# A change to a kernel

A Trainium2 kernel in raw Bass. Each change is traced through the code before it is run; then its result is given, and at the end why.

## The inputs

From the reference program:

~~~python
D_MODEL = 1024
BATCH = 1
SEQ = 512
DEPTH = 1
CHUNK = 64
GMLP_BLOCK = 128
GMLP_GROUPS = 4
GMLP_WIDTH = D_MODEL
GMLP_GROUP_DIM = GMLP_WIDTH // GMLP_GROUPS
SB_HEADS = 16
SB_HEAD_DIM = 64
SB_WIDTH = SB_HEADS * SB_HEAD_DIM
SB_QBLOCK = 128
D_FF = 2816
N_BRANCHES = 2
D_IN = 2 * GMLP_WIDTH + 3 * SB_WIDTH + N_BRANCHES * D_MODEL
EPS = 1e-6
HEAD_DIM = 64
N_SWA_HEADS = 8
N_SWA_KV = 2
WINDOW = 128
BLOCK = 128
N_DSA_HEADS = 4
N_IDX_HEADS = 4
IDX_DIM = 64
TOPK_MAX = 256
N_MEM_HEADS = 4
MEM_LEN = 256
N_BRANCH = 3
D_FF_2 = 4 * D_MODEL
ROPE_THETA = 10000.0
SWA_WIDTH = N_SWA_HEADS * HEAD_DIM
SWA_KV_WIDTH = N_SWA_KV * HEAD_DIM
DSA_WIDTH = N_DSA_HEADS * HEAD_DIM
MEM_WIDTH = N_MEM_HEADS * HEAD_DIM
IN_SPLITS = (SWA_WIDTH, SWA_KV_WIDTH, SWA_KV_WIDTH,
             DSA_WIDTH, HEAD_DIM, HEAD_DIM,
             N_IDX_HEADS * IDX_DIM, IDX_DIM, N_IDX_HEADS,
             MEM_WIDTH, N_BRANCH * D_MODEL)
D_IN_2 = sum(IN_SPLITS)
_drawn_inputs = setup_inputs
def setup_inputs(seed=0):
    out = dict(first_inputs(seed))
    for name, value in second_inputs(seed + 1).items():
        if name != "x":
            out[name + "_2"] = value
    return out
def setup_inputs(seed=0):
    import zlib
    import numpy as np
    out = dict(_drawn_inputs(seed))
    spreads = {}
    factors = {'b_gate': 4.069,
     'gmlp_ln_g': 3.45,
     'gmlp_ln_b': 3.111,
     'g_mix_2': 4.772,
     'b_gate_2': 28.043,
     'sinks_2': 64.0,
     'g_mem_2': 8.0,
     'g_mlp_2': 8.763,
     'g_final_2': 8.246}
    for name, (base, spread) in spreads.items():
        noise = np.random.default_rng([zlib.crc32(name.encode()), seed]).standard_normal(out[name].shape)
        drawn = base * np.exp(spread * noise) if base else spread * noise
        out[name] = __import__('jax').numpy.asarray(drawn.astype(out[name].dtype))
    for name, factor in factors.items():
        out[name] = (out[name] * factor).astype(out[name].dtype)
    return out
~~~

## The kernel

This version passes the check below. Parts that the changes do not touch are left out, as marked.

~~~python
from contextlib import ExitStack
import concourse.bass as bass
from concourse import mybir
from concourse.alu_op_type import AluOpType as ALU
ACT = mybir.ActivationFunctionType
AX = mybir.AxisListType
F32 = mybir.dt.float32
FR = mybir.dt.float32r
I32 = mybir.dt.int32
P = 128
BANK = 512
HD = 64
EPS = 1e-6
SCALE = HD ** -0.5
MASKED = -1e30
OUT_OF_REACH = -1e37
TAKEN = -3e38
ROUND = 1.5 * 2.0 ** 23
TWO_PI = (6.28125, 1.9350051879882812e-03, 3.0199159819567e-07)
PI = 3.1415925
CREDIT = ("pv_done", "wT_copied", "o_copied")
class Tally:
    def __init__(self):
        self.steps, self.i, self.per = dict.fromkeys(CREDIT, 1), None, {}
    def now(self, key, add=0):
        per = self.per.get(key, 0)
        return self.i * per + (self.steps.get(key, 0) + add) if per else self.steps.get(key, 0) + add
    def next(self, key, by=1):
        assert self.i is None or key in self.per, key
        self.steps[key] = self.steps.get(key, 0) + by
        return self.now(key)
    def unit(self):
        u = self.next("unit") - 1
        c, per = self.steps["unit"] - 1, self.per.get("unit", 0)
        assert per % 2 == 0
        landed = self.i * (16 * per) + 32 * (c // 2 + 1) if per else 32 * (c // 2 + 1)
        return u, c % 2, landed
    def loop(self, eng, turns, **per):
        return _Loop(self, eng, turns, per)
class _Loop:
    def __init__(self, tally, eng, turns, per):
        self.t, self.turns, self.per = tally, turns, per
        self.ctx = eng.Fori(0, turns)
    def __enter__(self):
        self.t.i, self.t.per = self.ctx.__enter__(), self.per
        self.before = dict(self.t.steps)
        return self.t.i
    def __exit__(self, *a):
        t = self.t
        if a[0] is None:
            made = {k: n - self.before.get(k, 0) for k, n in t.steps.items()}
            assert {k: n for k, n in made.items() if n} == self.per, (made, self.per)
            for k, n in self.per.items():
                t.steps[k] = self.before.get(k, 0) + n * self.turns
        t.i, t.per = None, {}
        return self.ctx.__exit__(*a)
def build(nc, A, out):
    D, S = A["x"].shape[2], A["x"].shape[1]
    KT, TT = D // P, S // P
    M_LEN = A["mem_2"].shape[1]
    PCOLS = 1732
    V_S, K_D, V_D, Q_I, K_I, W_I, Q_M = 640, 1024, 1088, 1152, 1408, 1472, 1476
    KDUP = PCOLS
    TILE_COLS = [0, 128, 256, 384, 768, 896, Q_I, Q_I + 128, Q_M, Q_M + 128] + [KDUP + P * j for j in range(4)]
    QS, QD, QI, QM, KS, KD, KI = 0, 4, 6, 8, 10, 12, 13
    ROWS = [("ff1_norm", 8), ("mix_norm", 8), ("ff2_norm", 8), ("g_mix_2", 8), ("g_mem_2", 8),
            ("g_mlp_2", 8), ("b_gate", 16), ("b_gate_2", 24)]
    COL = {name: sum(r for _, r in ROWS[:j]) for j, (name, _) in enumerate(ROWS)}
    NCOLS = sum(r for _, r in ROWS)
    HALVES_FF2, HALVES_MLP = 70, 138
    OB = [P * b * (b + 1) // 2 for b in range(TT)]
    ctx = ExitStack()
    with ctx:
        def sb(name, shape, dt=F32):
            return ctx.enter_context(nc.sbuf_tensor(name, shape, dt))
        def sem(name):
            return ctx.enter_context(nc.semaphore(name))
# ... lines 78 to 88 left out
        before = wsT[:, 0, :]
# ... lines 90 to 93 left out
        SS, VAR, REC, ROOT, NEW, R = (stat[:, 4 * j:4 * j + 4] for j in range(6))
# ... lines 95 to 99 left out
        def layout(gap, *tensors):
            with ExitStack() as c:
                if gap:
                    c.enter_context(nc.sbuf_tensor("gap_" + tensors[0][0], [P, gap], F32))
                return [c.enter_context(nc.sbuf_tensor(n, s, d)) for n, s, d in tensors]
# ... lines 105 to 125 left out
        o_hi, o_lo = layout(4 * T16, ("o_hi", [P, 8, S], FR), ("o_lo", [P, 8, S], FR))
        gates2, merged2 = layout(0, ("gates2", [P, 24, S], F32), ("merged2", [P, KT, S], F32))
        m2_hi, m2_lo = layout(0, ("m2_hi", [P, KT, S], FR), ("m2_lo", [P, KT, S], FR))
        flat = tmp[:, :, :, :].rearrange("p a b c -> p (a b c)")
        ang, turns, r_sin, r_cos, sin_t, cos_t, misc = (trig[:, j, :] for j in range(7))
        freq, pos_f = misc[:, 0:32], misc[:, 32:36]
        ps = ctx.enter_context(nc.psum_tensor("ps", [P, 8, BANK], F32))
# ... lines 133 to 139 left out
        half_ready = sem("half_ready")
        half_freed = sem("half_freed")
        prod_ready = sem("prod_ready")
        acthi_ready = sem("acthi_ready")
        operand_ready = sem("operand_ready")
        made = sem("made")
        masks_made = sem("masks_made")
        cols_tr = sem("cols_tr")
        cols_ready = sem("cols_ready")
        sq_ready = sem("sq_ready")
        var_ready = sem("var_ready")
        root_ready = sem("root_ready")
        xn_ready = sem("xn_ready")
        xn_used = sem("xn_used")
        out_ready = sem("out_ready")
        dve_step = sem("dve_step")
        vg_copied = sem("vg_copied")
        ln_ready = sem("ln_ready")
        mix_ready = sem("mix_ready")
        mix_copied = sem("mix_copied")
        pair_ready = sem("pair_ready")
        z_ready = sem("z_ready")
        sig_ready = sem("sig_ready")
        masked_ready = sem("masked_ready")
        w_ready = sem("w_ready")
        wT_ready = sem("wT_ready")
        wT_copied = sem("wT_copied")
        pv_done = sem("pv_done")
        o_copied = sem("o_copied")
        trig_ready = sem("trig_ready")
        sin_ready = sem("sin_ready")
        rope_ready = sem("rope_ready")
        tr_ready = sem("tr_ready")
        tr_copied = sem("tr_copied")
        z_freed = sem("z_freed")
        iscore_ready = sem("iscore_ready")
        causal_ready = sem("causal_ready")
        logit_ready = sem("logit_ready")
        exp_ready = sem("exp_ready")
        prob_ready = sem("prob_ready")
        pT_ready = sem("pT_ready")
        pT_copied = sem("pT_copied")
        o_ready = sem("o_ready")
        stored = sem("stored")
        def kpn(name):
            return A[name][0].rearrange("(k p) n -> p k n", p=P)
        JOBS = []
        for b in range(TT):
            if b:
                JOBS += [("index", b, c, P * (b + 1)) for c in range(2)]
            JOBS += [("window", b, c, P * min(b + 1, 2)) for c in range(2)]
            JOBS += [("chosen", b, c, P * (b + 1)) for c in range(2)] + [("memory", b, 0, M_LEN)]
        SLABS = [(4 * c if kind == "index" else 1) for kind, _, c, _ in JOBS]
        DONE = [sum(SLABS[:j]) for j in range(len(JOBS) + 1)]
        GROUPS_BETWEEN = DONE[-1] // 8
        assert DONE[-1] == 32
        def heads_of(kind, c):
            if kind in ("chosen", "index"):
                return [(2 * c + e, BANK * e) for e in range(2)]
            return [(4 * c + g, BANK * (g % 2) + 256 * (g // 2)) for g in range(4)]
        block = ctx.enter_context(nc.Block())
        @block.sync
        def _(sp):
            n = Tally()
            def unit(parts):
                u, slot, _ = n.unit()
                if n.i is not None or u >= 2:
                    sp.wait_ge(lo_ready, u - 1)
                for dst, src in parts(raw[:, slot]):
                    sp.dma_start(dst, src).then_inc(raw_ready[slot], 16)
            def slabs(w, k0, m, c0, width=BANK):
                a = (m + 1) // 2
                unit(lambda r: [(r[:, 0:a, 0:width], w[:, k0:k0 + a, bass.ds(c0, width)]),
                                (r[:, a:m, 0:width], w[:, k0 + a:k0 + m, bass.ds(c0, width)])])
            def gate_up(name, c0):
                gate, up = kpn(name + "_w_gate"), kpn(name + "_w_up")
                for k0 in (0, 4):
                    unit(lambda r: [(r[:, :, 0:256], gate[:, k0:k0 + 4, bass.ds(c0, 256)]),
                                    (r[:, :, 256:512], up[:, k0:k0 + 4, bass.ds(c0, 256)])])
            def groups(name, turns, c0, width=BANK, k0=0, kt=KT):
                w = kpn(name)
                with n.loop(sp, turns, unit=kt // 4) as i:
                    for k in range(k0, k0 + kt, 4):
                        slabs(w, k, 4, i * width + c0, width)
            def ffn(name, first):
                down = kpn(name + "_w_down")
                if first:
                    gate_up(name, 0)
                with n.loop(sp, 8 - first, unit=2) as i:
                    gate_up(name, i * 256 + 256 * first)
                groups(name + "_w_down", 2, 0, kt=16)
                with n.loop(sp, 3, unit=2) as i:
                    gate_up(name, i * 256 + 2048)
                with n.loop(sp, 2, unit=2) as i:
                    for k0 in (16, 19):
                        slabs(down, k0, 3, i * BANK)
            for t in range(TT):
                sp.dma_start(x[:, t, :], A["x"][0, t * P:(t + 1) * P, :]).then_inc(x_in, 16)
            ffn("ff1", 1)
            groups("w_in", 2, 1024)
            groups("w_in", 4, 2048)
            groups("w_in", 2, 4096)
            groups("w_in", 2, 0)
            groups("w_in", 2, 5120)
            groups("w_branch_a", 2, 0)
            groups("w_in", 2, 6144)
            groups("w_branch_b", 2, 0)
            groups("w_out", 2, 0)
# ... lines 248 to 266 left out
        def _(pool):
# ... lines 268 to 276 left out
            for e in range(2):
                for c in range(2):
                    pool.dma_start(snk[:, 4 * c + 2 * e:4 * c + 2 * e + 2],
                                   A["sinks_2"][0].rearrange("(c a e) -> e c a", c=2, e=2)[e, c].partition_broadcast(P),
                                   allow_slow_non_contiguous=True).then_inc(const_in, 16)
            pool.dma_start(pos_i[:], A["positions_2"][0].rearrange("(t p) -> p t", p=P),
                           allow_slow_non_contiguous=True).then_inc(const_in, 16)
            pool.memset(ident[:], 0.0).then_inc(made, 1)
            pool.memset(ones_row[:], 1.0).then_inc(made, 1)
# ... lines 286 to 334 left out
        def _(pe):
            n = Tally()
            def three(out_, w, a, weights_first, first, last):
                (wh, wl), (ah, al) = w, a
                for j, (p, q) in enumerate(((wh, ah), (wh, al), (wl, ah))):
                    lhs, rhs = (p, q) if weights_first else (q, p)
                    mm = pe.matmul(out_, lhs, rhs, start=first and j == 0, stop=last and j == 2)
                return mm
            def group(act, units, weights_first, width=BANK, first_group=False, operands=()):
                k, kt = 0, sum(units)
                for j, m in enumerate(units):
                    u, slot, _ = n.unit()
                    pe.wait_ge(lo_ready, u + 1)
                    if operands:
                        pe.wait_ge(operand_ready, operands[j])
                    for s in range(m):
                        for b in range(4):
                            if k == 0 and b in (0, 2) and not first_group:
                                pe.wait_ge(half_freed, n.now("half_freed", -1 if b == 0 else 0))
                            wc = slice(b * P, (b + 1) * P) if weights_first else slice(0, width)
                            ac = slice(0, S) if weights_first else slice(b * P, (b + 1) * P)
                            mm = three(ps[:, b, 0:S if weights_first else width],
                                       (w_hi[:, slot, s, wc], w_lo[:, slot, s, wc]),
                                       (act[0][:, k, ac], act[1][:, k, ac]), weights_first, k == 0, k == kt - 1)
                            if k == kt - 1 and b in (1, 3):
                                mm.then_inc(half_ready, 1)
                        k += 1
                    if j < len(units) - 1:
                        mm.then_inc(weights_used, 1)
                n.next("half_freed", 2)
            def groups(turns, act, units, weights_first, width=BANK, new=()):
                operands = fresh(*new)
                with n.loop(pe, turns, unit=len(units), half_freed=2):
                    group(act, units, weights_first, width, operands=operands)
            def fresh(*new):
                before = n.now("operand_ready")
                if new:
                    n.next("operand_ready", new[-1])
                return [before + k for k in new]
            def norm_transposes(tiles):
                for t in range(tiles):
                    pe.wait_ge(xn_ready, n.next("xn_ready"))
                    for k in range(KT):
                        tr = pe.transpose(ps[:, k, t * P:(t + 1) * P],
                                          tmp[:, t % 2, k // 4, (k % 4) * P:(k % 4 + 1) * P], ident[:])
                    tr.then_inc(xn_used, 1)
            h = (h_hi, h_lo)
            hid = (hid_hi, hid_lo)
            def ffn(first):
                norm_transposes(TT)
                if first:
                    group(h, (4, 4), True, first_group=True, operands=fresh(4, 8))
                    groups(7, h, (4, 4), True)
                else:
                    groups(8, h, (4, 4), True, new=(4, 8))
                groups(2, hid, (4, 4, 4, 4), False, new=(2, 4, 6, 8))
                groups(3, h, (4, 4), True)
                groups(2, hid, (3, 3), False, new=(2, 3))
            pe.wait_ge(made, 3)
# ... lines 394 to 398 left out
            pe.wait_ge(cols_ready, 2)
            ffn(True)
            norm_transposes(TT)
            groups(2, h, (4, 4), False, new=(4, 8))
            groups(4, h, (4, 4), True)
            groups(2, h, (4, 4), False)
            pe.wait_ge(ln_ready, TT)
            for j in range(KT):
                if j >= 4:
                    pe.wait_ge(mix_copied, j - 3)
                for t in range(TT):
                    o = ps[:, 4 + j % 4, t * P:(t + 1) * P]
                    pe.matmul(o, vg[:, j, t, :], wsT[:, j // 2, :], start=True, stop=False)
                    mm = pe.matmul(o, ones_row[0:1, :], bs_row[0:1, (j // 2) * P:(j // 2 + 1) * P],
                                   start=False, stop=True)
                mm.then_inc(mix_ready, 1)
            groups(2, h, (4, 4), True)
            groups(2, h, (4, 4), True)
            groups(2, (ya_hi, ya_lo), (4, 4), True, new=(2, 4))
            pe.wait_ge(half_freed, n.now("half_freed"))
            with n.loop(pe, KT, pair_ready=3, sig_ready=8, w_ready=8, wT_copied=2, o_copied=1):
                pe.wait_ge(pair_ready, n.next("pair_ready", 3))
                for hh in range(2):
                    half = slice(HD * hh, HD * hh + HD)
                    for b in range(TT):
                        if hh:
                            pe.wait_ge(sig_ready, n.next("sig_ready"))
                        pe.matmul(ps[:, 4 + b, 0:P * (b + 1)], pair[half, 0, b * P:(b + 1) * P],
                                  pair[half, 1, 0:P * (b + 1)], start=True, stop=True).then_inc(z_ready, 1)
                n.next("sig_ready", 4)
                for hh in range(2):
# ... lines 430 to 440 left out
                    for s, at in enumerate((0, 512, 896, 1152)):
                        mm = pe.matmul(ps[HD * hh:HD * hh + HD, 3, s * P:S],
                                       pair[:, 2, s * P + HD * hh:s * P + HD * hh + HD],
                                       wT[:, at:at + S - s * P], start=s == 0, stop=s == TT - 1,
                                       skip_group_check=True)
                    mm.then_inc(pv_done, 1)
                n.next("o_copied")
            pe.wait_ge(o_copied, n.now("o_copied"))
            groups(2, h, (4, 4), True)
            groups(2, h, (4, 4), True, new=(1, 2))
            groups(2, (m_hi, m_lo), (4, 4), False, new=(2, 4))
            ffn(False)
            norm_transposes(M_LEN // P)
            operands = fresh(4, 8)
            for j in range(2):
# ... lines 456 to 458 left out
                for s in range(4):
                    k = 4 * j + s
                    for b in range(4):
                        if k == 0 and b in (0, 2):
                            pe.wait_ge(half_freed, n.now("half_freed", -1 if b == 0 else 0))
                        keys = b < 2
                        wc = slice(b * P, (b + 1) * P) if keys else slice(256, 512)
                        ac = slice(0, M_LEN) if keys else slice((b - 2) * P, (b - 1) * P)
                        mm = three(ps[:, b, 0:256], (w_hi[:, slot, s, wc], w_lo[:, slot, s, wc]),
                                   (h_hi[:, k, ac], h_lo[:, k, ac]), keys, k == 0, k == KT - 1)
                        if k == KT - 1 and b in (1, 3):
                            mm.then_inc(half_ready, 1)
                if j == 0:
# ... lines 472 to 485 left out
            def scores(j):
                kind, b, c, nk = JOBS[j]
                if j:
                    pe.wait_ge(z_freed, j)
                for g, at in heads_of(kind, c):
                    half = slice(HD * (g % 2), HD * (g % 2) + HD)
                    q0 = {"window": QS, "chosen": QD, "index": QI, "memory": QM}[kind] + g // 2
                    if kind == "window":
                        k = qkT[half, KS + c, (b + 1) * P - nk:(b + 1) * P]
                    elif kind == "memory":
                        k = memT[half, g // 2, :]
                    else:
                        k = qkT[half, KI if kind == "index" else KD, 0:nk]
                    mm = pe.matmul(ps[:, 4 + at // BANK, at % BANK:at % BANK + nk],
                                   qkT[half, q0, b * P:(b + 1) * P], k, start=True, stop=True)
                mm.then_inc(z_ready, 1)
            def transposes(j):
                kind, b, c, nk = JOBS[j]
                pe.wait_ge(prob_ready, n.next("prob_ready"))
                pe.wait_ge(o_copied, n.now("o_copied"))
                heads = heads_of(kind, c)
                for g, at in heads:
                    for kb in range(nk // P):
                        to = kb * len(heads) * P + (g % len(heads)) * P
                        tr = pe.transpose(ps[:, 6 + to // BANK, to % BANK:to % BANK + P],
                                          logits[:, at + kb * P:at + (kb + 1) * P], ident[:])
                tr.then_inc(pT_ready, 1)
            def values(j):
                kind, b, c, nk = JOBS[j]
                pe.wait_ge(pT_copied, n.next("pT_copied"))
                for g in range(4 if kind == "memory" else 1):
                    for kb in range(nk // P):
                        if kind == "window":
                            v = vals[:, b + 1 - nk // P + kb, HD * c:HD * c + HD]
                            w = slice(kb * BANK, (kb + 1) * BANK)
                        elif kind == "chosen":
                            v, w = vals[:, kb, 2 * HD:3 * HD], slice(kb * 256, (kb + 1) * 256)
                        else:
                            v = memv[:, kb, HD * g:HD * g + HD]
                            w = slice(kb * BANK + g * P, kb * BANK + (g + 1) * P)
                        mm = pe.matmul(ps[0:HD, 6, g * P:g * P + w.stop - w.start], v, pT[:, w],
                                       start=kb == 0, stop=kb == nk // P - 1)
                mm.then_inc(o_ready, 1)
                n.next("o_copied")
            def slab(at):
                nonlocal slot
                k = at % KT
                if k % 4 == 0:
                    u, slot, _ = n.unit()
                    pe.wait_ge(lo_ready, u + 1)
                for b in range(4):
                    if k == 0 and b in (0, 2):
                        pe.wait_ge(half_freed, n.now("half_freed", -1 if b == 0 else 0))
                    mm = three(ps[:, b, :], (w_hi[:, slot, k % 4, b * P:(b + 1) * P], w_lo[:, slot, k % 4, b * P:(b + 1) * P]),
                               (h_hi[:, k, :], h_lo[:, k, :]), True, k == 0, k == KT - 1)
                    if k == KT - 1 and b in (1, 3):
                        mm.then_inc(half_ready, 1)
                if k == 3:
                    mm.then_inc(weights_used, 1)
                if k == KT - 1:
                    n.next("half_freed", 2)
            slot = 0
            scores(0)
            for j, job in enumerate(JOBS):
                if j + 1 < len(JOBS):
                    scores(j + 1)
                for at in range(DONE[j], DONE[j + 1]):
                    slab(at)
                if job[0] != "index":
                    transposes(j)
                    values(j)
            groups(6 - GROUPS_BETWEEN, h, (4, 4), True)
            swa, rest = fresh(1, 2)
            for _ in range(2):
                group((o_hi[:, 0:4, :], o_lo[:, 0:4, :]), (4,), True, operands=[swa])
                group((o_hi[:, 4:6, :], o_lo[:, 4:6, :]), (2,), True, operands=[rest])
                group((o_hi[:, 6:8, :], o_lo[:, 6:8, :]), (2,), True)
            groups(2, (m2_hi, m2_lo), (4, 4), False, new=(2, 4))
            norm_transposes(TT)
            for c in range(2):
                groups(4, h, (4, 4), True, new=() if c else (4, 8))
                groups(2, hid, (4, 4, 4, 4), False, new=(2, 4, 6, 8))
        @block.scalar
        def _(act):
            n = Tally()
            def split(units):
                for j in range(units):
                    _, slot, landed = n.unit()
                    if j:
                        act.wait_ge(weights_used, n.next("weights_used"))
                    elif n.i is not None or n.now("half_ready"):
                        act.wait_ge(half_ready, n.now("half_ready"))
                    act.wait_ge(raw_ready[slot], landed)
                    act.activation(w_hi[:, slot], raw[:, slot], ACT.Copy).then_inc(hi_ready, 1)
            def complete():
                act.wait_ge(half_ready, n.next("half_ready"))
            def passed(halves=2):
                n.next("half_ready", halves)
                n.next("half_freed", halves)
            def dve_groups(turns, units):
                with n.loop(act, turns, unit=units, weights_used=units - 1, half_ready=2, half_freed=2):
                    split(units)
                    passed()
            def copy_groups(turns, dst):
                with n.loop(act, turns, unit=2, weights_used=1, half_ready=2, half_freed=2) as i:
                    split(2)
                    for hf in range(2):
                        complete()
                        to = dst(i, hf)
                        act.activation(to, ps[:, 2 * hf:2 * hf + 2, 0:to.shape[2]], ACT.Copy).then_inc(half_freed, 1)
                        n.next("half_freed")
            def high(dst, src):
                act.wait_ge(prod_ready, n.next("prod_ready"))
                act.activation(dst, src, ACT.Copy).then_inc(acthi_ready, 1)
            def root():
                act.wait_ge(var_ready, n.next("var_ready"))
                act.activation(ROOT, REC, ACT.Sqrt).then_inc(root_ready, 1)
            def squares(src):
                act.activation(stat[:, 96:97], ident[:, 0:1], ACT.Sqrt)
                if n.now("half_freed"):
                    act.wait_ge(half_freed, n.now("half_freed", -1))
                for t in range(2):
                    act.activation(ps[:, 4 + 2 * t:6 + 2 * t, :],
                                   src[:, t, :].rearrange("p (a b) -> p a b", a=2), ACT.Square,
                                   accum_out=SS[:, t:t + 1]).then_inc(sq_ready, 1)
                root()
            def norm(src, tiles, gain):
                squares(src)
                act.wait_ge(xn_used, n.next("xn_used", tiles))
                for k in range(KT):
                    act.activation(h_hi[:, k, 0:tiles * P], ps[:, k, 0:tiles * P], ACT.Copy,
                                   scale=cols[:, gain + k:gain + k + 1]).then_inc(acthi_ready, 1)
            def gate_groups(turns, dst, bias, tile0=0):
                with n.loop(act, turns, unit=2, weights_used=1, half_ready=2, half_freed=2) as i:
                    split(2)
                    for b in range(4):
                        if b % 2 == 0:
                            complete()
                        a = act.activation(dst[:, bass.ds(i * 4 + (b + tile0), 1), :], ps[:, b:b + 1, :], ACT.Sigmoid,
                                           bias=cols[:, bass.ds(i * 4 + (b + bias), 1)])
                        if b % 2:
                            a.then_inc(half_freed, 1)
                            n.next("half_freed")
            def gate_up(i, tile0):
                split(2)
                complete()
                act.activation(tmp[:, 0], ps[:, 0:2, :], ACT.Silu).then_inc(half_freed, 1)
                n.next("half_ready")
                act.wait_ge(half_freed, n.next("half_freed", 2))
                act.activation(hid_hi[:, bass.ds(i * 2 + tile0, 2), :], tmp[:, 1], ACT.Copy).then_inc(acthi_ready, 1)
            def gates_up(turns, tile0):
                with n.loop(act, turns, unit=2, weights_used=1, half_ready=2, half_freed=2) as i:
                    gate_up(i, tile0)
            def ffn(gain, first=0):
                norm(x, TT, gain)
                if first:
                    gate_up(0, 0)
                gates_up(8 - first, 2 * first)
                dve_groups(2, 4)
                gates_up(3, 0)
                dve_groups(2, 2)
# ... lines 647 to 649 left out
            act.wait_ge(cols_ready, 2)
            ffn(COL["ff1_norm"], 1)
            norm(x, TT, COL["mix_norm"])
            with n.loop(act, 2, unit=2, weights_used=1, half_ready=2, half_freed=2) as i:
                split(2)
# ... lines 655 to 682 left out
            act.wait_ge(operand_ready, 8 + 11 + 8 + 4)
            gate_groups(2, merged, COL["b_gate"])
            dve_groups(2, 2)
            with n.loop(act, KT, z_ready=8, wT_ready=2, pv_done=2):
# ... lines 687 to 693 left out
                for hh in range(2):
# ... lines 695 to 698 left out
                    act.activation(wT[:, 512:1280].rearrange("p (a b) -> p a b", a=2), ps[:, 1:3, 0:384],
                                   ACT.Copy).then_inc(wT_copied, 1)
            gate_groups(2, gate_b, COL["b_gate"] + 8)
            act.wait_ge(o_copied, 1 + KT)
            for j in range(2):
# ... lines 704 to 709 left out
            dve_groups(2, 2)
            ffn(COL["ff2_norm"])
            squares(x)
            act.wait_ge(rows_in, 48)
            act.wait_ge(out_ready, TT)
            norm(mem_tok, M_LEN // P, COL["g_mem_2"])
            split(2)
            complete()
# ... lines 718 to 720 left out
            n.next("half_freed", 2)
            norm(x, TT, COL["g_mix_2"])
            copy_groups(2, lambda i, hf: proj[:, 2 * hf:2 * hf + 2, bass.ds(i * BANK, BANK)])
            copy_groups(2, lambda i, hf: proj[:, 2 * hf:2 * hf + 2, bass.ds(i * 354 + 1024, 354)])
# ... lines 725 to 727 left out
            for j in range(len(TILE_COLS)):
                act.wait_ge(tr_ready, j + 1)
                act.activation(qkT[:, j, :], ps[:, j % 8, :], ACT.Copy).then_inc(tr_copied, 1)
            between = [0, 0]
            def stream(done):
                while between[0] < 2 * GROUPS_BETWEEN and 4 * between[0] <= done:
                    if between[0] and between[0] % 2 == 0:
                        gates_out(between[1])
                        between[1] += 1
                    between[0] += 1
                    _, slot, landed = n.unit()
                    if between[0] % 2 == 0:
                        act.wait_ge(weights_used, n.next("weights_used"))
                    else:
                        act.wait_ge(half_ready, n.now("half_ready"))
                    act.wait_ge(raw_ready[slot], landed)
                    act.activation(w_hi[:, slot], raw[:, slot], ACT.Copy).then_inc(hi_ready, 1)
            def gates_out(i):
                for b in range(4):
                    if b % 2 == 0:
                        complete()
                    c = COL["b_gate_2"] + 4 * i + b
                    a = act.activation(gates2[:, 4 * i + b, :], ps[:, b, :], ACT.Sigmoid, bias=cols[:, c:c + 1])
                    if b % 2:
                        a.then_inc(half_freed, 1)
                        n.next("half_freed")
            z0 = n.now("z_ready")
            for j, (kind, b, c, nk) in enumerate(JOBS):
                stream(DONE[j])
                if kind == "index":
                    act.wait_ge(z_ready, z0 + j + 1)
                    act.wait_ge(prob_ready, n.now("prob_ready"))
                    act.activation(flat.rearrange("p (h s) -> p h s", h=4)[:, 2 * c:2 * c + 2, 0:nk],
                                   ps[:, 4:6, 0:nk], ACT.Relu).then_inc(z_freed, 1)
                    continue
                heads = heads_of(kind, c)
                act.wait_ge(logit_ready, n.next("logit_ready"))
                for g, (_, at) in enumerate(sorted(heads, key=lambda x: x[1])):
                    e = act.activation(logits[:, at:at + nk], logits[:, at:at + nk], ACT.Exp,
                                       bias=neg[:, g:g + 1], accum_out=tot[:, g:g + 1])
                if kind == "window":
                    e = act.activation(snk_e[:, 0:4], snk_e[:, 0:4], ACT.Exp)
                e.then_inc(exp_ready, 1)
                n.next("prob_ready")
                act.wait_ge(pT_ready, n.next("pT_ready"))
                w = (nk // P) * len(heads) * P
                act.activation(pT[:, 0:w], ps[:, 6:8, :].rearrange("p a b -> p (a b)")[:, 0:w],
                               ACT.Copy).then_inc(pT_copied, 1)
            gates_out(GROUPS_BETWEEN - 1)
            act.wait_ge(o_copied, 1 + KT + 20)
            for j in range(2):
                act.activation(o_hi[:, 4 * j:4 * j + 4, :], oT[:, 4 * j:4 * j + 4, :], ACT.Copy).then_inc(acthi_ready, 1)
            gate_groups(6 - GROUPS_BETWEEN, gates2, COL["b_gate_2"] + 4 * GROUPS_BETWEEN, 4 * GROUPS_BETWEEN)
            for c in range(2):
                for kind in range(3):
                    split(1)
                    for hf in range(2):
                        passed(1)
                        if kind == 2:
                            t = slice(4 * c + 2 * hf, 4 * c + 2 * hf + 2)
                            high(m2_hi[:, t, :], merged2[:, t, :])
            dve_groups(2, 2)
            norm(x, TT, COL["g_mlp_2"])
            for c in range(2):
                with n.loop(act, 4, unit=2, weights_used=1, half_ready=2, half_freed=2, prod_ready=2) as i:
                    split(2)
                    for hf in range(2):
                        complete()
                        act.activation(tmp[:, 0], ps[:, 2 * hf:2 * hf + 2, :], ACT.Relu).then_inc(half_freed, 1)
                        n.next("half_freed")
                        high(hid_hi[:, bass.ds(i * 4 + 2 * hf, 2), :], tmp[:, 1])
                if c == 0:
                    dve_groups(2, 4)
                else:
                    split(4)
                    passed()
                    split(3)
                    passed()
            squares(x)
        @block.vector
        def _(dve):
            n = Tally()
            def step(ins):
                ins.then_inc(dve_step, 1)
                dve.wait_ge(dve_step, n.next("dve_step"))
            def split(units):
                for _ in range(units):
                    _, slot, _ = n.unit()
                    dve.wait_ge(hi_ready, n.next("hi_ready"))
                    dve.tensor_tensor(w_lo[:, slot], raw[:, slot], w_hi[:, slot].bitcast(F32),
                                      ALU.subtract).then_inc(lo_ready, 1)
            def complete():
                dve.wait_ge(half_ready, n.next("half_ready"))
            def freed(ins):
                ins.then_inc(half_freed, 1)
                n.next("half_freed")
            def low(dst, src, hi):
                dve.wait_ge(acthi_ready, n.next("acthi_ready"))
                dve.tensor_tensor(dst, src, hi.bitcast(F32), ALU.subtract).then_inc(operand_ready, 1)
                n.next("operand_ready")
            def act_groups(turns):
                with n.loop(dve, turns, unit=2, hi_ready=2, half_ready=2, half_freed=2):
                    split(2)
                    n.next("half_ready", 2)
                    n.next("half_freed", 2)
            def rsqrt(w, src, scale):
                V, C, Q, N_, O = (a[:, 0:w] for a in (VAR, REC, ROOT, NEW, R))
                step(dve.tensor_scalar(V, src, scale, EPS, ALU.mult, ALU.add))
                dve.reciprocal(C, V).then_inc(var_ready, 1)
                dve.wait_ge(root_ready, n.next("root_ready"))
                step(dve.tensor_tensor(N_, Q, Q, ALU.mult))
                step(dve.tensor_tensor(N_, N_, V, ALU.mult))
                step(dve.tensor_scalar(N_, N_, -0.5, 1.5, ALU.mult, ALU.add))
                step(dve.tensor_tensor(O, Q, N_, ALU.mult))
            def squares(src, tiles):
                if tiles > 2 and n.now("half_freed"):
                    dve.wait_ge(half_freed, n.now("half_freed"))
                for t in range(2, tiles):
                    ins = dve.tensor_tensor_reduce(ps[:, 2 * t - 4:2 * t - 2, :].rearrange("p a b -> p (a b)"),
                                                   src[:, t, :], src[:, t, :], 1.0, 0.0, ALU.mult, ALU.add,
                                                   SS[:, t:t + 1])
                if tiles > 2:
                    step(ins)
                dve.wait_ge(sq_ready, n.next("sq_ready", 2))
                rsqrt(4, SS, 1.0 / D)
# ... lines 853 to 867 left out
            def last_norm(rows_at):
                squares(x, TT)
                dve.wait_ge(rows_in, rows_at)
                for t in range(TT):
                    dve.scalar_tensor_tensor(out=x[:, t, :], in0=x[:, t, :], scalar=R[:, t:t + 1], in1=rows[:],
                                             op0=ALU.mult, op1=ALU.mult).then_inc(out_ready, 1)
            def gate_up(turns):
                with n.loop(dve, turns, unit=2, hi_ready=2, half_ready=2, half_freed=2, acthi_ready=1, operand_ready=1) as i:
                    split(2)
                    dve.wait_ge(half_freed, n.next("half_freed"))
                    n.next("half_ready")
                    complete()
                    freed(dve.tensor_tensor(tmp[:, 1], tmp[:, 0], ps[:, 2:4, :], ALU.mult))
                    low(hid_lo[:, bass.ds(i * 2, 2), :], tmp[:, 1], hid_hi[:, bass.ds(i * 2, 2), :])
            def residual(turns, units, scale):
                with n.loop(dve, turns, unit=units, hi_ready=units, half_ready=2, half_freed=2) as i:
                    split(units)
                    add(i, scale)
            def add(i, scale):
                for hf in range(2):
                    complete()
                    to = x[:, 2 * hf:2 * hf + 2, bass.ds(i * BANK, BANK)]
                    freed(dve.scalar_tensor_tensor(out=to, in0=ps[:, 2 * hf:2 * hf + 2, :], scalar=scale, in1=to,
                                                   op0=ALU.mult, op1=ALU.add))
            def ffn(gain):
                norm(x, TT, gain)
                gate_up(8)
                residual(2, 4, 0.5)
                gate_up(3)
                residual(2, 2, 0.5)
# ... lines 898 to 904 left out
            dve.wait_ge(x_in, 16 * TT)
            ffn(COL["ff1_norm"])
            norm(x, TT, COL["mix_norm"])
            act_groups(2)
            with n.loop(dve, 4, unit=2, hi_ready=2, half_ready=2, half_freed=2, dve_step=9, root_ready=1) as i:
                split(1)
# ... lines 911 to 930 left out
                n.next("half_freed", 2)
            act_groups(2)
            with n.loop(dve, 2, unit=2, hi_ready=2, half_ready=2, half_freed=2, acthi_ready=2, operand_ready=2) as i:
                split(2)
                for hf in range(2):
# ... lines 936 to 941 left out
                    low(ya_lo[:, t, :], tmp[:, 1], ya_hi[:, t, :])
            act_groups(2)
            with n.loop(dve, 2, unit=2, hi_ready=2, half_ready=2, half_freed=2) as i:
                split(2)
# ... lines 946 to 954 left out
            with n.loop(dve, KT, masked_ready=16, dve_step=8, pv_done=2) as i:
# ... lines 956 to 964 left out
                dve.tensor_copy(qT[:, bass.ds(i, 1), :], ps[:, 3:4, :]).then_inc(o_copied, 1)
            act_groups(2)
            for j in range(2):
                t = slice(4 * j, 4 * j + 4)
# ... lines 969 to 979 left out
            residual(2, 2, 1.0)
            ffn(COL["ff2_norm"])
            last_norm(48)
            norm(mem_tok, M_LEN // P, COL["g_mem_2"])
            split(2)
            n.next("half_ready", 2)
            n.next("half_freed", 2)
            norm(x, TT, COL["g_mix_2"])
            step(dve.tensor_copy(pos_f, pos_i[:]))
            for t in range(TT):
# ... lines 990 to 999 left out
            dve.tensor_scalar(r_cos, r_cos, PI, -PI, ALU.min, ALU.max).then_inc(trig_ready, 1)
            act_groups(4)
            dve.wait_ge(sin_ready, 1)
            dve.wait_ge(half_freed, n.now("half_freed"))
# ... lines 1004 to 1023 left out
            def outputs(j):
                kind, b, c, nk = JOBS[j]
                dve.wait_ge(o_ready, n.next("o_ready"))
                tiles = 1 if kind == "chosen" else 2
                t0 = {"window": 2 * c, "chosen": 4 + c, "memory": 6}[kind]
                src = ps[0:HD, 6, 0:2 * P * tiles].rearrange("p (a e t) -> p a e t", a=tiles, e=2)
                for e in range(2):
                    ins = dve.tensor_copy(oT[HD * e:HD * e + HD, t0:t0 + tiles, b * P:(b + 1) * P], src[:, :, e, :])
                ins.then_inc(o_copied, 1)
            between = [0, 0]
            def stream(done):
                while between[0] < 2 * GROUPS_BETWEEN and 4 * between[0] <= done:
                    between[0] += 1
                    split(1)
            before = None
            for j, (kind, b, c, nk) in enumerate(JOBS):
                stream(DONE[j])
                if kind == "index":
                    if c == 0:
                        continue
# ... lines 1044 to 1049 left out
                        if g < 3:
                            step(ins)
                    ins.then_inc(iscore_ready, 1)
                    if before is not None:
                        outputs(before)
                        before = None
                    dve.wait_ge(causal_ready, b + 1)
                    for r in range(P // 8):
                        step(dve.max(mx, sc))
                        step(dve.match_replace(sc, mx, sc, TAKEN))
                    step(dve.tensor_scalar(sc, sc, 10 * OUT_OF_REACH, MASKED, ALU.is_gt, ALU.mult))
                    continue
                heads, row = (2, BANK) if kind == "chosen" else (4, 256)
                lg = logits[:].rearrange("p (h s) -> p h s", s=row)[:, :, 0:nk]
                z = ps[:, 4:6, :].rearrange("p a (c s) -> p (a c) s", s=row)[:, :, 0:nk]
                dve.wait_ge(z_ready, z0 + j + 1)
                dve.wait_ge(pT_ready, n.now("pT_ready"))
                n.next("pT_ready")
                if kind == "memory":
                    ins = dve.tensor_scalar(lg, z, SCALE, None, ALU.mult)
                else:
                    if kind == "chosen" and b == 0:
                        dve.wait_ge(causal_ready, 1)
                    if kind == "window":
                        dve.wait_ge(masks_made, 3)
                    mask = swa_mask[:, 256 - nk:256] if kind == "window" else flat[:, 0:nk]
                    ins = dve.scalar_tensor_tensor(out=lg, in0=z, scalar=SCALE,
                                                   in1=mask.unsqueeze(1).broadcast_to([P, heads, nk]),
                                                   op0=ALU.mult, op1=ALU.add)
                ins.then_inc(z_freed, 1)
                dve.wait_ge(z_freed, j + 1)
                step(dve.tensor_reduce(mx[:, 0:heads], lg, AX.X, ALU.max))
                if kind == "window":
                    sink = snk[:, 4 * c:4 * c + 4]
                    step(dve.tensor_tensor(mx[:, 0:4], mx[:, 0:4], sink, ALU.max))
                    dve.tensor_tensor(snk_e[:, 0:4], sink, mx[:, 0:4], ALU.subtract)
                dve.tensor_scalar(neg[:, 0:heads], mx[:, 0:heads], -1.0, None, ALU.mult).then_inc(logit_ready, 1)
                if before is not None:
                    outputs(before)
                before = j
                dve.wait_ge(exp_ready, n.next("exp_ready"))
                if kind == "window":
                    step(dve.tensor_tensor(tot[:, 0:4], tot[:, 0:4], snk_e[:, 0:4], ALU.add))
                step(dve.reciprocal(rec[:, 0:heads], tot[:, 0:heads]))
                dve.tensor_tensor(lg, lg, rec[:, 0:heads].unsqueeze(2).broadcast_to([P, heads, nk]),
                                  ALU.mult).then_inc(prob_ready, 1)
            outputs(before)
            n.next("half_ready", 2 * GROUPS_BETWEEN)
            n.next("half_freed", 2 * GROUPS_BETWEEN)
            for j in range(2):
                t = slice(4 * j, 4 * j + 4)
                low(o_lo[:, t, :], oT[:, t, :], o_hi[:, t, :])
            act_groups(6 - GROUPS_BETWEEN)
            for c in range(2):
                for kind in range(3):
                    split(1)
                    for hf in range(2):
                        complete()
                        t = slice(4 * c + 2 * hf, 4 * c + 2 * hf + 2)
                        g = slice(8 * kind + 4 * c + 2 * hf, 8 * kind + 4 * c + 2 * hf + 2)
                        banks = ps[:, 2 * hf:2 * hf + 2, :]
                        if kind == 0:
                            freed(dve.tensor_tensor(merged2[:, t, :], gates2[:, g, :], banks, ALU.mult))
                            continue
                        dve.tensor_tensor(tmp[:, 0], gates2[:, g, :], banks, ALU.mult).then_inc(half_freed, 1)
                        dve.wait_ge(half_freed, n.next("half_freed"))
                        ins = dve.tensor_tensor(merged2[:, t, :], merged2[:, t, :], tmp[:, 0], ALU.add)
                        if kind == 1:
                            step(ins)
                        else:
                            ins.then_inc(prod_ready, 1)
                            low(m2_lo[:, t, :], merged2[:, t, :], m2_hi[:, t, :])
            residual(2, 2, 1.0)
            norm(x, TT, COL["g_mlp_2"])
            for c in range(2):
                with n.loop(dve, 4, unit=2, hi_ready=2, half_ready=2, half_freed=2, acthi_ready=2, operand_ready=2) as i:
                    split(2)
                    for hf in range(2):
                        t = bass.ds(i * 4 + 2 * hf, 2)
                        n.next("half_ready")
                        dve.wait_ge(half_freed, n.next("half_freed"))
                        dve.wait_ge(operand_ready, n.now("operand_ready"))
                        dve.tensor_tensor(tmp[:, 1], tmp[:, 0], tmp[:, 0], ALU.mult).then_inc(prod_ready, 1)
                        low(hid_lo[:, t, :], tmp[:, 1], hid_hi[:, t, :])
                if c == 0:
                    residual(2, 4, 1.0)
                else:
                    for i in range(2):
                        split(4 - i)
                        add(i, 1.0)
            last_norm(64)
_INS = ["x", "ff1_norm", "ff1_w_gate", "ff1_w_up", "ff1_w_down", "mix_norm", "w_in", "b_gate",
        "gmlp_ln_g", "gmlp_ln_b", "gmlp_w_s", "gmlp_b_s", "w_branch_a", "w_branch_b", "w_out",
        "ff2_norm", "ff2_w_gate", "ff2_w_up", "ff2_w_down", "final_norm", "mem_2", "positions_2",
        "g_mix_2", "w_in_2", "b_gate_2", "sinks_2", "g_mem_2", "w_mem_kv_2", "w_proj_swa_2",
        "w_proj_dsa_2", "w_proj_mem_2", "w_out_2", "g_mlp_2", "w_mlp_in_2", "w_mlp_out_2", "g_final_2"]
def kernel(**inputs):
    import numpy as np
    import concourse.bacc as bacc
    from concourse.bass_utils import run_bass_kernel_spmd
    nc = bacc.Bacc("TRN2", target_bir_lowering=False, num_devices=1)
    arrays, aps = {}, {}
    def give(name, a):
        arrays[f"in_{name}"] = a
        aps[name] = nc.dram_tensor(f"in_{name}", a.shape, mybir.dt.from_np(a.dtype), kind="ExternalInput").ap()
# ... lines 1155 to 1159 left out
    out = nc.dram_tensor("out_0", shape, F32, kind="ExternalOutput").ap()
# ... lines 1161 to 1164 left out
~~~

## The check

Each version is built for the chip and then run in the instruction-level simulator with its race detector on. The run must end, and the outputs must be finite and agree with the reference within bounds. A version can fail by a data race, a semaphore race, a deadlock, NaN or inf, wrong values, a read of memory that it has not written, or a refusal by the build. The simulator fills memory that was never written with NaN and refuses most reads of bytes that still belong to an earlier tile. The race detector takes semaphore waits and drains, with what follows from them, as order. Queue order serves between TensorE's matmuls and transposes, except in the row-tile case below; on another engine it does not order a compute instruction's write after an earlier compute instruction's read, whatever the distance. It also counts as data races, when nothing orders them, two engines on one PSUM bank and 32-partition quadrant, reads included; two matmuls from different row tiles of one tiling mode into one bank and quadrant; and two Pool instructions in which different Q7 cores both read or both write the same 16 partitions, the cores being counted from each operand's start partition. A wait on an engine's compute instruction covers its earlier compute instructions. Most reads of SBUF or PSUM bytes last written under another tensor's name are refused, padding included.

## Change 1, to the kernel above

~~~diff
--- before.py
+++ after.py
@@ -189,10 +189,10 @@
                 JOBS += [("index", b, c, P * (b + 1)) for c in range(2)]
             JOBS += [("window", b, c, P * min(b + 1, 2)) for c in range(2)]
             JOBS += [("chosen", b, c, P * (b + 1)) for c in range(2)] + [("memory", b, 0, M_LEN)]
-        SLABS = [(4 * c if kind == "index" else 1) for kind, _, c, _ in JOBS]
+        SLABS = [{"index": 4 * c, "window": 2, "chosen": 2, "memory": 1}[kind] for kind, _, c, _ in JOBS]
         DONE = [sum(SLABS[:j]) for j in range(len(JOBS) + 1)]
-        GROUPS_BETWEEN = DONE[-1] // 8
-        assert DONE[-1] == 32
+        GROUPS_BETWEEN = 6
+        assert DONE[-1] == 8 * 6
         def heads_of(kind, c):
             if kind in ("chosen", "index"):
                 return [(2 * c + e, BANK * e) for e in range(2)]
@@ -554,7 +554,6 @@
                 if job[0] != "index":
                     transposes(j)
                     values(j)
-            groups(6 - GROUPS_BETWEEN, h, (4, 4), True)
             swa, rest = fresh(1, 2)
             for _ in range(2):
                 group((o_hi[:, 0:4, :], o_lo[:, 0:4, :]), (4,), True, operands=[swa])
@@ -777,7 +776,6 @@
             act.wait_ge(o_copied, 1 + KT + 20)
             for j in range(2):
                 act.activation(o_hi[:, 4 * j:4 * j + 4, :], oT[:, 4 * j:4 * j + 4, :], ACT.Copy).then_inc(acthi_ready, 1)
-            gate_groups(6 - GROUPS_BETWEEN, gates2, COL["b_gate_2"] + 4 * GROUPS_BETWEEN, 4 * GROUPS_BETWEEN)
             for c in range(2):
                 for kind in range(3):
                     split(1)
@@ -1099,7 +1097,6 @@
             for j in range(2):
                 t = slice(4 * j, 4 * j + 4)
                 low(o_lo[:, t, :], oT[:, t, :], o_hi[:, t, :])
-            act_groups(6 - GROUPS_BETWEEN)
             for c in range(2):
                 for kind in range(3):
                     split(1)
~~~

### Trace

1. The diff, hunk by hunk.
 - Hunk 1 alters `SLABS` (window and chosen jobs go from 1 slab to 2), sets `GROUPS_BETWEEN` to 6 and asserts 48. It moves where `slab` calls and `stream` units fall, so it touches banks 0 to 3, `w_hi`/`w_lo` slots, `lo_ready`, `hi_ready`, `weights_used`, `half_ready` and `half_freed`.
 - Hunk 2 removes the TensorE tail loop `groups(6 - GROUPS_BETWEEN, ...)`.
 - Hunk 3 removes the matching `gate_groups` on ScalarE.
 - Hunk 4 removes the matching `act_groups` on VectorE.

2. The assert. TT = 4. Each b has two window jobs (4 slabs), two chosen (4) and one memory (1), so 9. Four blocks give 36. Index jobs for b = 1 to 3 give 0 + 4 each, so 12. The sum is 48, and `assert DONE[-1] == 8 * 6` holds. The old sum was 20 + 12 = 32, which agrees with the old constant.

3. Removed tails. Before, 4 groups ran between jobs and 2 in the loops; now 6 run between. Units stay at 12 on each of the three engines: PE has 48/4, and ACT and DVE have `2 * GROUPS_BETWEEN`. `n.next("half_ready", 2 * GROUPS_BETWEEN)` on DVE counts 12 halves, as do six `gates_out` calls. Gate columns 4·i for i up to 5 reach 23 of 24. The printed counts balance. The `sp` lines that feed these weights are left out; the consumed number of units is unchanged.

4. Placement on PE. Iteration j issues `scores(j + 1)`, then slabs `DONE[j]` to `DONE[j+1]`-1, then `transposes(j)` and `values(j)`. Each slab with `k % 4 == 0` waits `pe.wait_ge(lo_ready, u + 1)`.
 Placement on ACT and DVE: `stream(DONE[j])` at the start of job j makes unit m only if `4 * between[0] <= done`.
 The question: can a job's slabs need a unit that `stream(DONE[j])` has not made?
 That happens when a multiple of 4 lies strictly inside the job's slab range.

5. First trips, b = 0. DONE for jobs 0 to 4 is 0, 2, 4, 6, 8. Units 0, 1 and 2 begin at slabs 0, 4 and 8, each exactly at a job start. `gates_out(0)` in `stream(8)` needs slabs 0 to 7, issued in iterations 0 to 3. These trips go through.

6. b = 1. Job 5 (index c = 0) has DONE 9 and no slab. Job 6 (index c = 1) has slabs 9 to 12, and slab 12 needs unit 3, which `stream(9)` does not make. Does this stop? ACT's index branch waits `z_ready` for `scores(6)`, issued in iteration 5, and an already due `prob_ready`, then `continue`s. It reaches job 7 with `stream(13)` and makes unit 3. DVE's index work, including `outputs(4)`, needs of PE only work issued earlier, and it too reaches `stream(13)`. PE is released. An index job may cross a unit boundary because it needs no transpose.

7. Job 7 (window c = 0) has slabs 13 and 14; no boundary. Job 8 (window c = 1) has DONE 15 and slabs 15 and 16. Slab 16 begins unit 4. `stream(15)` stops because 16 <= 15 is false, so unit 4 is left to `stream(17)` at job 9 on both engines.

8. Can ACT reach job 9? In job 8 it is given `logit_ready` by DVE, since `scores(8)` ran in iteration 7, and does its Exp. Then it meets `act.wait_ge(pT_ready, n.next("pT_ready"))`, which only `transposes(8)` satisfies. In PE's queue that follows slab 16, held at `pe.wait_ge(lo_ready, u + 1)`. `lo_ready` for unit 4 comes from DVE's `split(1)`, after `hi_ready` from ACT's `stream(17)`, which lies behind the `pT_ready` wait.
 DVE can finish job 8 through `prob_ready`, then sticks in `stream(17)` on `hi_ready`. SP's fetched `raw` cannot release any of them. The cycle is PE → DVE → ACT → PE, and no other printed increment breaks it.

9. The old spacing for comparison: one slab per non-index job means such a job holds only slab DONE[j], whose unit is made by `stream(DONE[j])`. Crossings could occur only in index jobs, where step 6 shows release.

10. Remaining places. `z_freed` and the PSUM banks keep their users; `scores(9)` before the stuck slab gets `z_freed` from job 8's DVE work. No new operand or tensor appears, and no earlier fault was found in the changed lines.

11. Weighing: the cycle at job 8, slab 16, is fixed by program order on every schedule. The forecast is a deadlock in the second block's second window job, before any output is written.

Verdict before the run: it deadlocks (chance of passing: 3 in 100).

### Result

The version deadlocked.

~~~text
DeadlockException: Deadlock detected!
simulate(): machine quiescent with 36 timeline(s) still parked — deadlock:
  core 0 I-1211: parked on SemWait { wait: SyncWait { sync_type: semaphore, id: 143, ant_name: Some("iscore_ready"), wait_mode: sem_ge_imm, wait_value: Some(2), wait_reg: None }, receive_overhead_ns: 8 }
  core 0 I-4529: parked on SemWait { wait: SyncWait { sync_type: semaphore, id: 109, ant_name: Some("half_freed"), wait_mode: sem_ge_imm, wait_value: Some(113), wait_reg: None }, receive_overhead_ns: 29 }
  core 0 I-7461: parked on SemWait { wait: SyncWait { sync_type: semaphore, id: 148, ant_name: Some("pT_ready"), wait_mode: sem_ge_imm, wait_value: Some(7), wait_reg: None }, receive_overhead_ns: 8 }
~~~

## Trying a fix

Steps 7 and 8 found it: `pT_ready` 7 is job 8's wait, the seventh softmax job. `half_freed` 113 is slab 16's first bank wait, supplied like unit 4 by `stream(17)`. Repair: start units at job starts.

~~~diff
--- before.py
+++ after.py
@@ -190,5 +190,5 @@
             JOBS += [("window", b, c, P * min(b + 1, 2)) for c in range(2)]
             JOBS += [("chosen", b, c, P * (b + 1)) for c in range(2)] + [("memory", b, 0, M_LEN)]
-        SLABS = [{"index": 4 * c, "window": 2, "chosen": 2, "memory": 1}[kind] for kind, _, c, _ in JOBS]
+        SLABS = [{"index": 4 * c, "window": 2, "chosen": 2, "memory": 0 if b else 4}[kind] for kind, b, c, _ in JOBS]
         DONE = [sum(SLABS[:j]) for j in range(len(JOBS) + 1)]
         GROUPS_BETWEEN = 6
~~~

Block 0 now holds 12 slabs, and each later block holds 4 in its second index job and 8 in window and chosen jobs. The sum stays 48, and every multiple of 4 falls on a job start, so `stream(DONE[j])` makes each unit before its job's `pT_ready` wait. The risk is hidden: `gates_out` 4 and 5 write `gates2` tiles 16 to 23 during attention, and left-out layouts may share those bytes with live tensors. Chance of passing: 68 in 100.

The patched version passed the check.

The patched version passed, and was not run on a chip. This cures the fault. It confirms the repair, not "supplied like unit 4 by `stream(17)`": `stream(13)` had made slab 16's weights. "Start units at job starts" asks too much: with at most 4 slabs in a job, only a multiple of 8 that falls in a job with transposes must stand at its start. Memory jobs after block 0 lose their slab. The sum-only assert does not guard the starts. The `gates2` worry guessed at left-out layouts.

## Why change 1 failed

Rule, from the code: a slab that opens a column group must not stand ahead of `transposes(j)` in a job whose `stream(DONE[j])` has not freed the previous group.

Slab 16 has `k == 0`, so it needs banks that `gates_out(1)` frees. ScalarE calls that only once `4 * between[0] <= done` with `between[0]` at 4. `stream(15)` refuses, and `stream(17)` lies behind job 8's wait for the transposes, which TensorE issues after slab 16. Weights play no part: they were already there, so TensorE and ScalarE alone hold each other. Pool's `iscore_ready` wait belongs to block 2 and is likely a bystander.

Before the change a job with transposes held one slab, so a group could open there only at the job's start. Index jobs, which may hold a boundary, need no transpose. A chip would hang too: the semaphore cycle is in the program.

The trace in hindsight. Right outcome, job 8 and slab 16 (steps 7 and 8), but the wrong wait.

Step 4's test takes unit m of `stream` for PE's unit m. ScalarE and VectorE run one unit ahead: `split` waits `weights_used` before its second unit, and the last `split(4)` and `split(3)` make 7 where PE uses 8. The first extra unit is likely in left-out lines.

Step 6, "makes unit 3" and "PE is released": slab 12's weights came with `stream(8)`, so TensorE was not held there.

Step 7, "unit 4 is left to `stream(17)`": `stream(13)` made it.

Step 8, "held at `pe.wait_ge(lo_ready, u + 1)`": the hold is on `half_freed`. Its cycle "PE → DVE → ACT → PE" is PE and ACT alone.

Step 9, "whose unit is made by `stream(DONE[j])`": true only as a bound; it was made for an earlier slab count. The patched version puts every unit at a job start, so its pass does not tell the two waits apart; the failing message does.

To carry over. When interleaved work is re-dealt among jobs, check for each job that every wait placed before the result another engine needs, the bank-freeing wait as well as the weight wait, is met by work that the other engine issues before it waits for that result. Establish first how far ahead the weight producer runs.
